# A change to a kernel

A Trainium2 kernel in raw Bass. Each change is traced through the code before it is run; then its result is given, and at the end why.

## The inputs

From the reference program:

~~~python
D_MODEL = 1024
BATCH = 1
SEQ = 1024
DEPTH = 1
CHUNK = 64
WINDOW = 128
WIN_CHUNKS = WINDOW // CHUNK
HEAD_DIM = 64
N_Q_HEADS = 8
N_KV_HEADS = 2
GQA_GROUP = N_Q_HEADS // N_KV_HEADS
ATTN_WIDTH = N_Q_HEADS * HEAD_DIM
KV_WIDTH = N_KV_HEADS * HEAD_DIM
ROPE_THETA = 10000.0
SSM_WIDTH = D_MODEL // 2
SSM_GROUP = 16
SSM_GROUPS = SSM_WIDTH // SSM_GROUP
SSM_STATE = 64
DT_MIN = 0.001
DT_MAX = 0.1
MEM_LEN = 256
X_HEADS = 4
X_HEAD_DIM = 128
X_WIDTH = X_HEADS * X_HEAD_DIM
N_BRANCH = 3
D_FF = 4 * D_MODEL
EPS = 1e-6
NEG_INF = -1e30
_IN_SIZES = [ATTN_WIDTH, KV_WIDTH, KV_WIDTH, SSM_WIDTH, X_WIDTH, N_BRANCH * D_MODEL]
_IN_SPLITS = [int(v) for v in np.cumsum(_IN_SIZES)[:-1]]
IN_COLS = int(sum(_IN_SIZES))
kernel_name = 'chunk_causal_hybrid_swa_s5_memxattn_block'
~~~

The reference program's inputs, by name, type and shape:

~~~text
x: float32 [1, 1024, 1024]
mem: float32 [1, 256, 1024]
positions: int32 [1, 1024]
g_mix_pre: float32 [1, 1024]
g_mix_post: float32 [1, 1024]
g_mem: float32 [1, 1024]
g_mlp_pre: float32 [1, 1024]
g_mlp_post: float32 [1, 1024]
sinks: float32 [1, 8]
w_in: float32 [1, 1024, 4864]
w_mem_kv: float32 [1, 1024, 1024]
ssm_A_re: float32 [1, 32, 64]
ssm_A_im: float32 [1, 32, 64]
ssm_log_dt: float32 [1, 32]
ssm_B_re: float32 [1, 32, 64, 16]
ssm_B_im: float32 [1, 32, 64, 16]
ssm_C_re: float32 [1, 32, 16, 64]
ssm_C_im: float32 [1, 32, 16, 64]
ssm_D: float32 [1, 512]
w_glu: float32 [1, 512, 1024]
w_branch_attn: float32 [1, 512, 1024]
w_branch_ssm: float32 [1, 512, 1024]
w_branch_mem: float32 [1, 512, 1024]
w_out: float32 [1, 1024, 1024]
w_up: float32 [1, 1024, 4096]
w_down: float32 [1, 4096, 1024]
~~~

## The kernel

This version passes the check below. Parts that the changes do not touch are left out, as marked.

~~~python
from contextlib import ExitStack, contextmanager
import numpy as np
import concourse.bass as bass
from concourse import mybir
P = 128
D = 1024
L = 1024
KT = D // P
NT = L // P
MEM = 256
HD = 64
CH = 64
NCH = L // CH
W512 = 512
BT = W512 // P
XH = 4
DFF = 4096
EPS = 1e-6
STEP = 8
NC8 = L // STEP
NPAIR = 16
SG = 16
ST = 64
RP = 4
C_V, C_U, C_QX, C_G = 640, 768, 1280, 1792
# ... lines 26 to 32 stand in the diff
          ("glu", 16), ("mergeM", 16), ("mergeS", 16), ("out", 28), ("upA", 4), ("mlp", 192)]
OUT_ORDER = ["w0", "w1", "w2", "h0", "w3", "h1", "w4", "h2", "w5", "h3", "w6", "h4", "w7", "h5", "h6", "h7"]
FIRST = {}
_n = 0
for _name, _count in STAGES:
    FIRST[_name] = _n
# ... lines 39 to 45 left out
        c = float(np.floor(value / 2.0 ** (e - bits + 1)) * 2.0 ** (e - bits + 1))
        out.append(c)
        value -= c
    return out + [float(np.float32(value))]
# ... lines 50 to 55 stand in the diff
def pv_event(g, part):
    if part < 2:
        return part if g == 0 else 2 + 3 * (g - 1) + part
    return 4 + 3 * g if g < 7 else 23
# ... lines 60 to 70 left out
def hybrid_layer(nc, a, out):
    f32, f32r, i32 = mybir.dt.float32, mybir.dt.float32r, mybir.dt.int32
    ALU, ACT, AX = mybir.AluOpType, mybir.ActivationFunctionType, mybir.AxisListType
    add, sub, mul = ALU.add, ALU.subtract, ALU.mult
    ctx = ExitStack()
    with ctx:
        def sb(name, shape, dt=f32, stack=ctx):
            return stack.enter_context(nc.sbuf_tensor(name, shape, dt))
        def sem(name):
            return ctx.enter_context(nc.semaphore(name))
# ... lines 81 to 94 left out
        ldt = sb("ldt", [NPAIR, 2])
        rho = sb("rho", [P, NPAIR])
        sb("pad", [P, 40])
        raw = sb("raw", [P, 2, UNIT])
        whi = sb("whi", [P, 2, UNIT], f32r)
        wlo = sb("wlo", [P, 2, UNIT], f32r)
        hThi = sb("hThi", [P, KT, L], f32r)
        hTlo = sb("hTlo", [P, KT, L], f32r)
        tok = sb("tok", [P, 4096])
        yst = sb("yst", [P, 4, 512])
        yst2 = yst[:, 0:2, :]
        second = yst[:, 2:4, :].rearrange("p a b -> p (a b)")
        cut = lambda lo, n: second[:, lo:lo + n]
        spar = cut(0, 48).rearrange("p (a k) -> p a k", a=3)
# ... lines 109 to 112 left out
        scr = sb("scr", [P, 2, 512])
        with ExitStack() as att:
            kmT = sb("kmT", [P, XH, MEM], f32, att)
            vm = sb("vm", [P, 2, W512], f32, att)
# ... lines 117 to 125 stand in the diff
                junk = ov("junk", [P, D])
            with overlay() as ov:
                prob = ov("prob", [P, 16, 512])
                pT = ov("pT", [P, 2, 2, 512])
# ... lines 130 to 132 left out
                with overlay() as ov2:
                    vwin = ov2("vwin", [P, NCH, P])
        with overlay() as ov:
            sB = ov("sB", [P, 2, NPAIR, SG])
# ... lines 137 to 143 left out
            wT = ov("wT", [P, 2, RP, P])
            uT = ov("uT", [P, 2 * RP, P])
            E = ov("E", [P, 2, RP, NC8])
            v5 = ov("v5", [P, 2, RP, NC8])
            z5 = ov("z5", [P, 2, RP, NC8])
            xs = ov("xs", [P, 2, RP, NC8])
            t1 = ov("t1", [P, 512])
            t2 = ov("t2", [P, 512])
            t3 = ov("t3", [P, 512])
            t4 = ov("t4", [P, 512])
        with overlay() as ov:
# ... lines 155 to 161 stand in the diff
        gl = [t[:, :, :, :].rearrange("p a b c -> p (a b) c") for t in (E, v5, z5, xs)]
        craw = z5[:, :, :, :].rearrange("p a r (d x) -> p a r d x", d=2)
        sload = scr[0:NPAIR, 0, 0:384].rearrange("p (a x) -> p a x", a=3)
        y_dram = nc.dram_tensor("y_scratch", (2, BT, P, L), f32, kind="Internal").ap()
        g_dram = nc.dram_tensor("gate_scratch", (3, KT, P, L), f32, kind="Internal").ap()
        x1_dram = nc.dram_tensor("x1_scratch", (L, D), f32, kind="Internal").ap()
        banks = [ctx.enter_context(nc.psum_tensor(f"bank{b}", [P, 512], f32)) for b in range(8)]
# ... lines 169 to 181 stand in the diff
        trig_arg, trig_done = sem("trig_arg"), sem("trig_done")
        x_exp, x_prob = sem("x_exp"), sem("x_prob")
        s_exp, s_prob, sink_arg, sink_exp = sem("s_exp"), sem("s_prob"), sem("sink_arg"), sem("sink_exp")
        turned, rope_done = sem("turned"), sem("rope_done")
        y_sent = [sem(f"y_sent{s}") for s in range(2)]
        g_sent = [sem(f"g_sent{s}") for s in range(2)]
        gate_in = [sem(f"gate_in{s}") for s in range(4)]
        y_loaded = [sem(f"y_loaded{s}") for s in range(4)]
        y_hi, y_lo = sem("y_hi"), sem("y_lo")
        s5_in, s5_small_in = sem("s5_in"), sem("s5_small_in")
        s5_near, s5_dt = sem("s5_near"), sem("s5_dt")
        s5_trig, s5_trig_done = sem("s5_trig"), sem("s5_trig_done")
        s5_x, s5_ca, s5_xs, s5_du, gelu_done = sem("s5_x"), sem("s5_ca"), sem("s5_xs"), sem("s5_du"), sem("gelu_done")
        acc_zero = sem("acc_zero")
        merged = sem("merged")
        m_hi, m_lo = sem("m_hi"), sem("m_lo")
        post_gains = sem("post_gains")
        x_back, x1_made, x1_sent, h2_made = [sem("x_back0"), sem("x_back1")], sem("x1_made"), sem("x1_sent"), sem("h2_made")
        sq_o, sq_x = sem("sq_o"), sem("sq_x")
        f_sq, f_hi, f_lo = sem("f_sq"), sem("f_hi"), sem("f_lo")
        sq_f = sem("sq_f")
        last_gain = sem("last_gain")
        x1_back = [sem(f"x1_back{s}") for s in range(3)]
        out_made, out_sent = sem("out_made"), [sem(f"out_sent{s}") for s in range(3)]
        chain = sem("chain")
        block = ctx.enter_context(nc.Block())
        def wait_free(eng, n, it=0, per=0):
            if n >= 8:
                eng.wait_ge(bank_free[n % 8], n // 8 + it * (per // 8))
        def wait_full(eng, n, it=0, per=0):
            eng.wait_ge(bank_full[n % 8], n // 8 + 1 + it * (per // 8))
        def wait_taken(eng, n, it=0, per=0):
            eng.wait_ge(bank_free[n % 8], n // 8 + 1 + it * (per // 8))
        def parts(u):
            if u in (U_OUT + 2, U_OUT + 3):
                h = slice(2 * (u - U_OUT - 2), 2 * (u - U_OUT - 2) + 2)
# ... lines 218 to 231 stand in the diff
            return (whi[:, u % 2, :].rearrange("p (k c) -> p k c", c=w), wlo[:, u % 2, :].rearrange("p (k c) -> p k c", c=w))
# ... lines 233 to 240 stand in the diff
                v = raw[:, u % 2, :].rearrange("p (k c) -> p k c", k=kt)
                s = src.rearrange("(k p) c -> p k c", p=P)
                h = kt // 2
                return [(v[:, 0:h, :], s[:, 0:h, :]), (v[:, h:kt, :], s[:, h:kt, :])]
# ... lines 245 to 253 stand in the diff
                u = U_Q + s
                v = raw[:, u % 2, :].rearrange("p (k i j c) -> p k i j c", k=KT, i=2, j=2)
                src = w_in[:, 0:512].rearrange("(k p) (j i c) -> p k i j c", p=P, j=2, c=HD)
                load(u, [(v[:, :, i, j, :], src[:, :, 2 * s + i, j, :]) for i in range(2) for j in range(2)])
            load(U_KV, cols(U_KV, w_in[:, 512:768]))
            gate = lambda i: load(U_GATE[i], cols(U_GATE[i], w_in[:, C_G + 256 * i:C_G + 256 * (i + 1)]))
            gate(0)
            for s in range(2):
                load(U_U + s, cols(U_U + s, w_in[512 * s:512 * s + 512, C_U:C_U + W512], BT))
# ... lines 263 to 269 left out
            for s in range(2):
                u = U_GLU + s
                v = raw[:, u % 2, :].rearrange("p (k h c) -> p k h c", k=BT, h=2)
                src = a["w_glu"][0].rearrange("(k p) (h c) -> p k h c", p=P, h=2)
# ... lines 274 to 285 left out
            for t in range(NT):
                sp.wait_ge(out_made, t + 1)
                if t < NT - 1:
                    sp.dma_start(out[0, t * P:(t + 1) * P, :], tok[:, (1 + t % 3) * D:(2 + t % 3) * D]).then_inc(out_sent[t % 3], 16)
            c = (1 + (NT - 1) % 3) * D
            sp.dma_start(out[0, (NT - 1) * P:, 0:512], tok[:, c:c + 512]).then_inc(out_sent[1], 16)
            sp.wait_ge(out_made, NT + 1)
            sp.dma_start(out[0, (NT - 1) * P:, 512:D], tok[:, c + 512:c + D]).then_inc(out_sent[1], 16)
            for s, count in enumerate((3, 4, 2)):
                sp.wait_ge(out_sent[s], 16 * count)
        @block.gpsimd
        def _(pool):
            g = nc.gpsimd
            g.memset(ident[:, :], 0.0).then_inc(consts, 1)
            g.memset(halfpi[:, :], float(np.float32(np.pi / 2))).then_inc(consts, 1)
            pool.wait_ge(consts, 2)
# ... lines 302 to 318 stand in the diff
            sk = a["sinks"][0].rearrange("(c h) -> h c", h=2)
            for h in range(2):
                g.dma_start(sinkb[64 * h:64 * h + 64, :], sk[h].partition_broadcast(64), allow_slow_non_contiguous=True).then_inc(sinks_in, 16)
            def gates_out(i):
# ... lines 323 to 326 left out
            for q in range(8):
                wait_taken(pool, FIRST["xpv"] + pv_event(q, 2))
# ... lines 329 to 340 left out
            g.dma_start(Dbc[:, :], a["ssm_D"][0].partition_broadcast(P)).then_inc(s5_in, 16)
            gates_out(2)
            pool.wait_ge(s5_in, 112)
            for r in range(4):
                for e in range(2):
                    wait_taken(pool, FIRST[f"s5a{r}"] + e)
                sl = uc[:, 8 * r:8 * r + 8, :, :]
                dd = Dbc[:, P * r:P * r + P].rearrange("p (g c) -> p g c", c=SG).unsqueeze(2).to_broadcast([P, 8, STEP, SG])
                g.tensor_tensor(sl, sl, dd, mul).then_inc(s5_du, 1)
                pool.wait_ge(s5_x, r + 1)
                for kind, odd, power in ((0, 0, 1), (0, 1, 0), (1, 0, 0)):
                    for ri in range(2):
                        dst = near[:, kind, ri, :, :].rearrange("p a (m j c) -> p a m j c", j=2, c=SG)[:, :, :, odd, :]
                        src = Xp[:, ri, :, (7 - power) * SG:(8 - power) * SG].unsqueeze(2).to_broadcast([P, RP, 4, SG])
                        g.tensor_copy(dst, src).then_inc(s5_near, 1)
                gates_out(3 + 2 * r)
                gates_out(4 + 2 * r)
            def y_piece(pc):
                if pc >= 4:
                    pool.wait_ge(y_lo, pc - 3)
                b, half, k = pc // 8, pc % 8 // 4, pc % 4
                g.dma_start(yst[:, k, :], y_dram[b, k, :, half * 512:half * 512 + 512]).then_inc(y_loaded[k], 16)
            def gate_back(i):
# ... lines 364 to 366 left out
                g.dma_start(tok[:, (i % 4) * L:(i % 4 + 1) * L], g_dram[b, i % 8]).then_inc(gate_in[i % 4], 16)
# ... lines 368 to 399 left out
            g.dma_start(tok[:, 0:D], a["g_mix_post"][0].partition_broadcast(P)).then_inc(post_gains, 16)
            pool.wait_ge(merged, 44)
            g.dma_start(tok[:, D:2 * D], a["g_mlp_pre"][0].partition_broadcast(P)).then_inc(post_gains, 16)
# ... lines 403 to 410 left out
            g.dma_start(tok[:, 0:D], a["g_mlp_post"][0].partition_broadcast(P)).then_inc(last_gain, 16)
# ... lines 412 to 415 left out
            def x1_load(t):
                g.dma_start(tok[:, (1 + t % 3) * D:(2 + t % 3) * D], x1_dram[t * P:(t + 1) * P, :]).then_inc(x1_back[t % 3], 16)
# ... lines 418 to 423 left out
        def _(act):
            A = nc.scalar
            def copy_out(n, dst, src=None):
                wait_full(act, n)
                A.activation(dst, banks[n % 8][:, :] if src is None else src, ACT.Copy).then_inc(bank_free[n % 8], 1)
            def square(idx):
# ... lines 430 to 483 stand in the diff
                    for m in range(4):
                        rows = slice(32 * m, 32 * m + 32)
                        ins = A.activation(sinT[rows, :], sinT[rows, :], ACT.Sin, scale=1.0 if m % 2 else -1.0)
                    ins.then_inc(trig_done, 1)
            act.wait_ge(s5_trig, 1)
            A.activation(small[:, 5, :], small[:, 5, :], ACT.Sin, scale=-1.0, bias=halfpi[:, 0:1]).then_inc(s5_trig_done, 1)
            A.activation(small[:, 4, :], small[:, 4, :], ACT.Sin).then_inc(s5_trig_done, 1)
            for e in range(16):
                wait_taken(act, FIRST["xsc"] + e)
                A.activation(prob[:, e, :], prob[:, e, :], ACT.Exp).then_inc(x_exp, 1)
            def turn(i):
                e = ROPE[i]
                src = qwin[:, e // 4, (e // 2) % 2, 8 * (e % 2):8 * (e % 2) + 8, :] if e < 8 else \
                    kT[:, 512 * (e % 2):512 * (e % 2) + 512].rearrange("p (n c) -> p n c", c=CH)
                dst = scr[:, i % 2, :].rearrange("p (n c) -> p n c", c=CH)
# ... lines 499 to 505 left out
            for s in range(2):
                n0 = FIRST["q"] + 4 * s
# ... lines 508 to 514 left out
            n0 = FIRST["kv"]
# ... lines 516 to 527 left out
            def gates(i, between=None):
                n0 = FIRST[f"g{i}"]
# ... lines 530 to 532 left out
                for gp in range(4 * i, 4 * i + 4):
# ... lines 534 to 537 left out
                    A.activation(scr[:, gp % 2, :], banks[n % 8][:, :], ACT.Sigmoid).then_inc(bank_free[n % 8], 1)
# ... lines 539 to 541 left out
            for e in range(16):
                act.wait_ge(sink_arg, e + 1)
                pe4 = prob[:, e, :].rearrange("p (s k) -> p s k", s=4)
                if e < 2:
                    A.activation(pe4[:, 0:2, 0:64], pe4[:, 0:2, 0:64], ACT.Exp)
                    A.activation(pe4[:, 2:4, :], pe4[:, 2:4, :], ACT.Exp).then_inc(s_exp, 1)
                else:
                    A.activation(prob[:, e, :], prob[:, e, :], ACT.Exp).then_inc(s_exp, 1)
            A.activation(sinkx[:, :, :], sinkx[:, :, :], ACT.Exp).then_inc(sink_exp, 1)
            n0 = FIRST["u"]
# ... lines 552 to 562 left out
            for ri in range(2):
                n = FIRST["spc"] + ri
                wait_full(act, n)
                src = banks[n % 8][:, :].rearrange("p (k g o) -> p g k o", g=2, o=SG)
                A.activation(cpk[0:64, ri, :, :], src[0:64, 0, :, :], ACT.Copy)
                A.activation(cpk[64:P, ri, :, :], src[64:P, 1, :, :], ACT.Copy).then_inc(bank_free[n % 8], 1)
            for r in range(4):
                n0 = FIRST[f"s5a{r}"]
# ... lines 571 to 575 left out
                for e in range(2):
                    n = FIRST[f"s5m{r}"] + e
                    wait_full(act, n)
                    for m in range(4):
                        rows = slice(32 * m, 32 * m + 32)
                        src = banks[n % 8][rows, :].rearrange("p (b x) -> p b x", b=4)[:, :, 0:P - 32 * m]
                        dst = Mt[rows, :, :].rearrange("p (q g) x -> p g q x", g=2)[:, e, :, 32 * m:P]
# ... lines 583 to 585 left out
            def y_piece(pc, hi):
                half, k = pc % 8 // 4, pc % 4
# ... lines 588 to 598 left out
            for e in range(8):
                n = FIRST["yg"] + e
                dst = hThi[:, e // 2, :].rearrange("p (c i) -> p i c", i=STEP)[:, 4 * (e % 2):4 * (e % 2) + 4, :]
# ... lines 602 to 609 left out
            for s in range(2):
                n0 = FIRST["glu"] + 8 * s
# ... lines 612 to 665 left out
            def mlp(it, first, last):
                if not first:
                    prep_hi(act, U_MLP + 1, FIRST["mlp"] - 1, it, 4, 24)
                for pc, (s, c, h) in enumerate(UP_FIRST if first else UP_LATER):
# ... lines 670 to 678 left out
                    A.activation(scr[:, pc % 2, :], banks[n % 8][:, :], ACT.Relu).then_inc(bank_free[n % 8], 1)
                    act.wait_ge(f_sq, it * 8 + pc + 1)
                    A.activation(yhi[:, 2 * s + c, h * 512:h * 512 + 512], yst[:, pc % 4, :], ACT.Copy).then_inc(f_hi, 1)
# ... lines 682 to 700 left out
        def _(dve):
# ... lines 702 to 719 left out
            def reduce_angle(x, k):
                do(V.tensor_scalar(k, x, float(np.float32(1 / (2 * np.pi))), MAGIC, mul, add))
                do(V.tensor_scalar(k, k, MAGIC, None, sub))
# ... lines 723 to 726 left out
            def cmul(o, x, y, t):
                mark(V.tensor_tensor(t[0], x[0], y[0], mul))
                mark(V.tensor_tensor(t[1], x[1], y[1], mul))
                mark(V.tensor_tensor(t[2], x[0], y[1], mul))
                mark(V.tensor_tensor(t[3], x[1], y[0], mul))
                settle()
# ... lines 733 to 740 stand in the diff
                dve.wait_ge(square_sum, 2 * pair + 2)
                mark(V.tensor_scalar(v, sumsq[:, c], 1.0 / D, EPS, mul, add))
                mark(V.tensor_scalar(nv, sumsq[:, c], -0.5 / D, -0.5 * EPS, mul, add))
                settle()
                do(V.tensor_scalar(y.bitcast(i32), v.bitcast(i32), -0.5, RSQRT_SEED, mul, add))
                for _ in range(3):
                    do(V.tensor_tensor(t, y, y, mul))
                    do(V.tensor_tensor(t, t, nv, mul))
                    do(V.scalar_tensor_tensor(out=y, in0=t, scalar=1.5, in1=y, op0=add, op1=mul))
            def norm_h(idx):
                if idx >= 2:
                    for e in range(2):
                        wait_full(dve, norm_event(idx - 2, e))
                if idx in (0, 2):
                    dve.wait_ge(gain2_in if idx else gains_in, 16)
                V.scalar_tensor_tensor(out=hst[:, idx % 2, :], in0=xtile(idx), scalar=rs[:, idx:idx + 1],
                                       in1=(gmem if idx < 2 else gpre)[:, :], op0=mul, op1=mul).then_inc(h_made, 1)
# ... lines 758 to 788 stand in the diff
            reduce_angle(sinT[:, :], cosT[:, :])
            dve.sem_inc(trig_arg, 1)
            sm = [small[:, k, :] for k in range(12)]
            def exp_exact(o, x, t):
# ... lines 793 to 795 left out
                do(V.tensor_scalar(k, k, MAGIC, None, sub))
# ... lines 797 to 807 left out
            wait_taken(dve, FIRST["spar"])
# ... lines 809 to 817 left out
            for e in range(16):
# ... lines 819 to 824 left out
                V.scalar_tensor_tensor(out=prob[:, e, :].rearrange("p (h m) -> p h m", h=2), in0=ps, scalar=XS,
                                       in1=m2.unsqueeze(2).to_broadcast([P, 2, MEM]), op0=mul, op1=sub).then_inc(bank_free[n % 8], 1)
            def x_normalise(e):
# ... lines 828 to 832 left out
                V.tensor_tensor(pe2, pe2, d2.unsqueeze(2).to_broadcast([P, 2, MEM]), mul).then_inc(x_prob, 1)
# ... lines 834 to 839 left out
            def rope(i):
                e = ROPE[i]
                half = slice((e % 2) * 512, (e % 2) * 512 + 512)
# ... lines 843 to 971 left out
            for r in range(4):
# ... lines 973 to 998 left out
                for e in range(2):
# ... lines 1000 to 1009 left out
                    dve.sem_inc(bank_free[n % 8], 1)
# ... lines 1011 to 1025 left out
                for e in range(2):
                    n = FIRST[f"s5y{r}"] + e
                    dst = uc[:, 8 * r:8 * r + 8, :, :].rearrange("p (q g) i o -> p g q (i o)", g=2)[:, e]
                    wait_full(dve, n)
                    V.tensor_tensor(dst, banks[n % 8][:, :].rearrange("p (q x) -> p q x", q=4), dst, add).then_inc(bank_free[n % 8], 1)
            prep_lo(dve, U_GATE[11] + 1)
            def y_piece(pc, hi, lo):
                half, k = pc % 8 // 4, pc % 4
                h = slice(half * 512, half * 512 + 512)
                dve.wait_ge(y_hi, pc + 1)
                V.tensor_tensor(lo[:, k, h], yst[:, k, :], hi[:, k, h].bitcast(f32), sub).then_inc(y_lo, 1)
            for pc in range(8):
                y_piece(pc, yhi, ylo)
# ... lines 1039 to 1045 stand in the diff
                for j in range(8):
                    n, d, h = FIRST["mergeA"] + 8 * s + j, 4 * s + j // 2, slice((j % 2) * 512, (j % 2) * 512 + 512)
                    if j % 2 == 0:
                        dve.wait_ge(gate_in[d % 4], 16 * (s + 1))
                    wait_full(dve, n)
                    V.tensor_tensor(acc[:, d, h], banks[n % 8][:, :], tok[:, (d % 4) * L + h.start:(d % 4) * L + h.stop], mul)\
                        .then_inc(merged, 1)
                    dve.wait_ge(merged, 8 * s + j + 1)
                    dve.sem_inc(bank_free[n % 8], 1)
                    if s:
                        y_piece(8 + j, hThi[:, 4:8, :], hTlo[:, 4:8, :])
            for s in range(2):
                prep_lo(dve, U_GLU + s + 1)
                for j in range(4):
# ... lines 1060 to 1063 left out
                    V.tensor_tensor(yst[:, j, :], banks[n % 8][:, :], scr[:, j % 2, :], mul).then_inc(bank_free[n % 8], 1)
                    dve.wait_ge(y_hi, 16 + 4 * s + j + 1)
                    V.tensor_tensor(ylo[:, 2 * s + j // 2, h], yst[:, j, :], yhi[:, 2 * s + j // 2, h].bitcast(f32), sub).then_inc(y_lo, 1)
            def m_lo_part(k):
                dve.wait_ge(m_hi, k + 1)
                V.tensor_tensor(hTlo[:, k, :], acc[:, k, :], hThi[:, k, :].bitcast(f32), sub).then_inc(m_lo, 1)
            for b, (stage, u) in enumerate((("mergeM", U_MERGE_M), ("mergeS", U_MERGE_S))):
                dve.wait_ge(merged, 16 * (b + 1))
                for s in range(2):
                    prep_lo(dve, u + s + 1)
                    for j in range(8):
# ... lines 1075 to 1078 left out
                        V.tensor_tensor(scr[:, j % 2, :], banks[n % 8][:, :], tok[:, (d % 4) * L + h.start:(d % 4) * L + h.stop], mul)\
                            .then_inc(bank_free[n % 8], 1)
# ... lines 1081 to 1098 left out
            def h2(t):
# ... lines 1100 to 1103 left out
                rstd(sumsq[:, 18 + t:19 + t])
                V.scalar_tensor_tensor(out=tok[:, (2 + t % 2) * D:(3 + t % 2) * D], in0=yx[:, t % 2, :], scalar=stat[:, 1:2],
                                       in1=tok[:, D:2 * D], op0=mul, op1=mul).then_inc(h2_made, 1)
            def h2_lo(t):
# ... lines 1108 to 1114 stand in the diff
            for step in OUT_ORDER[:-2]:
                t = int(step[1])
                if step[0] == "w":
                    if t == 7:
                        prep_lo(dve, U_MLP)
                        prep_lo(dve, U_MLP + 1)
# ... lines 1121 to 1128 left out
            def mlp(it, first, last):
                if not first:
                    prep_lo(dve, U_MLP + 1, it, 4)
                for pc, (s, c, hf) in enumerate(UP_FIRST if first else UP_LATER):
# ... lines 1133 to 1138 left out
                    V.tensor_tensor(yst[:, pc % 4, :], scr[:, pc % 2, :], scr[:, pc % 2, :], mul).then_inc(f_sq, 1)
                    dve.wait_ge(f_hi, it * 8 + pc + 1)
                    V.tensor_tensor(ylo[:, ct, h], yst[:, pc % 4, :], yhi[:, ct, h].bitcast(f32), sub).then_inc(f_lo, 1)
# ... lines 1142 to 1144 left out
                for s in range(2):
                    if s:
                        prep_lo(dve, U_MLP + 4, it, 4)
                    for t in range(NT):
# ... lines 1149 to 1153 left out
                        V.tensor_tensor(acc[:, t, h], banks[n % 8][:, :], acc[:, t, h], add).then_inc(bank_free[n % 8], 1)
# ... lines 1155 to 1181 left out
            for i, (t, s) in enumerate(LAST_DOWN):
                n, h = n_last + i, slice(s * 512, s * 512 + 512)
                wait_full(dve, n)
                V.tensor_tensor(acc[:, t, h], banks[n % 8][:, :], acc[:, t, h], add).then_inc(bank_free[n % 8], 1)
# ... lines 1186 to 1193 left out
        def _(pe):
            T = nc.tensor
            def product(dst, lhs, rhs, kt, start=True, stop=True, ready=None):
                for k in range(kt):
                    if ready:
                        ready(k)
                    for i, (p, q) in enumerate(((0, 0), (0, 1), (1, 0))):
                        ins = T.matmul(dst, lhs(k)[p], rhs(k)[q], start=start and k == 0 and i == 0,
# ... lines 1202 to 1210 stand in the diff
                    ins = T.transpose(banks[n % 8][:, i * P:i * P + P] if dsts is None else dsts[i], src, ident[:, :])
                ins.then_inc(bank_full[n % 8], 1)
            def norm_transposes(idx):
                pe.wait_ge(h_made, idx + 1)
                for e in range(2):
                    transposes(norm_event(idx, e), [hst[:, idx % 2, (4 * e + i) * P:(4 * e + i + 1) * P] for i in range(4)])
            hT = lambda sl: (lambda k: (hThi[:, k, sl], hTlo[:, k, sl]))
            half = lambda h: slice(h * 512, h * 512 + 512)
            pe.wait_ge(consts, 3)
            norm_transposes(0)
            norm_transposes(1)
# ... lines 1222 to 1244 stand in the diff
                for j in pieces:
                    n = n0 + j
# ... lines 1247 to 1266 stand in the diff
                for hh in range(2):
                    h = 2 * (e % 2) + hh
                    ins = T.matmul(banks[n % 8][:, hh * 256:hh * 256 + 256], tokq[:, h, (e // 2) * P:(e // 2 + 1) * P],
                                   kmT[:, h, :], start=True, stop=True)
                ins.then_inc(bank_full[n % 8], 1)
            for s in range(2):
                project(U_Q + s, FIRST["q"] + 4 * s)
            project(U_KV, FIRST["kv"])
# ... lines 1275 to 1281 left out
            for q in range(8):
# ... lines 1283 to 1285 left out
                for m in range(2):
                    wait_taken(pe, FIRST["xpv"] + pv_event(q, m))
# ... lines 1288 to 1291 left out
                ins.then_inc(bank_full[n % 8], 1)
            gates = lambda i, pieces=range(4): project(U_GATE[i], FIRST[f"g{i}"], pieces)
            def window_scores(first):
                for e in range(first, first + 8, 2):
                    for j in range(2):
                        wait_free(pe, score_event(e + j))
                    for sl in range(4):
                        ch, pair = e + sl // 2, sl % 2
                        k0, nk = (0, 64) if ch == 0 else (64 * (ch - 1), P)
                        for j in range(2):
# ... lines 1302 to 1304 left out
                            if sl == 3:
                                ins.then_inc(bank_full[score_event(e + j) % 8], 1)
# ... lines 1307 to 1317 left out
            for s in range(2):
                u = U_U + s
                unit(u)
                hi, lo = wviews(u, BT)
                for i in range(STEP):
# ... lines 1323 to 1327 left out
                    if s:
                        ins.then_inc(bank_full[n % 8], 1)
            gates(1)
            pe.wait_ge(s_prob, 16)
            for e in range(4):
                wait_taken(pe, FIRST["vwin"] + e)
# ... lines 1334 to 1360 left out
            for r in range(4):
                n0 = FIRST[f"s5a{r}"]
# ... lines 1363 to 1383 left out
                halves = [slice(64 * g, 64 * g + 64) for g in range(2)]
# ... lines 1385 to 1401 left out
                cols = [slice(pr * P, pr * P + P) for pr in range(RP)]
# ... lines 1403 to 1419 left out
            def branch(stage, first, rhs, pieces):
                for s in range(2):
                    unit(first + s)
                    hi, lo = wviews(first + s, BT)
# ... lines 1424 to 1433 left out
            for s in range(2):
                u = U_GLU + s
                unit(u)
                hi, lo = wviews(u, BT)
# ... lines 1438 to 1480 left out
            def mlp(it, first, last):
                for pc, (s, cc, hf) in enumerate(UP_FIRST if first else UP_LATER):
# ... lines 1483 to 1490 left out
                    hi, lo = wviews(u, KT)
# ... lines 1492 to 1494 left out
                for i, (t, s) in enumerate(down):
# ... lines 1496 to 1498 left out
                    hi, lo = wviews(U_MLP + 2 + s, BT)
# ... lines 1500 to 1530 left out
~~~

## The check

Each version is built for the chip and then run in the instruction-level simulator with its race detector on. The run must end, and the outputs must be finite and agree with the reference within bounds. A version can fail by a data race, a semaphore race, a deadlock, NaN or inf, wrong values, a read of memory that it has not written, or a refusal by the build. The simulator fills memory that was never written with NaN and refuses most reads of bytes that still belong to an earlier tile. The race detector takes semaphore waits and drains, with what follows from them, as order. Queue order serves between TensorE's matmuls and transposes, except in the row-tile case below; on another engine it does not order a compute instruction's write after an earlier compute instruction's read, whatever the distance. It also counts as data races, when nothing orders them, two engines on one PSUM bank and 32-partition quadrant, reads included; two matmuls from different row tiles of one tiling mode into one bank and quadrant; and two Pool instructions in which different Q7 cores both read or both write the same 16 partitions, the cores being counted from each operand's start partition. A wait on an engine's compute instruction covers its earlier compute instructions. Most reads of SBUF or PSUM bytes last written under another tensor's name are refused, padding included.

## Change 1, to the kernel above

~~~diff
--- before.py
+++ after.py
@@ -26,7 +26,7 @@
 UNIT = 2048
 U_MEM, U_QX, U_Q, U_KV, U_U, U_MERGE_A, U_GLU, U_MERGE_M, U_MERGE_S, U_OUT, U_MLP = 0, 4, 6, 8, 10, 23, 25, 27, 29, 31, 35
 U_GATE = [9, 12, 13] + list(range(14, 23))
-STAGES = [("front", 28), ("spar", 1), ("qx", 8), ("xsc", 16), ("q", 8), ("kv", 4), ("xpv", 24), ("ssc0", 8), ("g0", 4), ("vwin", 4),
+STAGES = [("front", 24), ("qx", 12), ("spar", 1), ("xsc", 16), ("q", 8), ("kv", 4), ("xpv", 24), ("ssc0", 8), ("g0", 4), ("vwin", 4),
           ("ssc1", 8), ("u", 8), ("g1", 4), ("spv", 24), ("g2", 4), ("spc", 2), ("s5a0", 6), ("g3", 4),
           ("s5m0", 2), ("g4", 4), ("s5y0", 2), ("s5a1", 6), ("g5", 4), ("s5m1", 2), ("g6", 4), ("s5y1", 2), ("s5a2", 6),
           ("g7", 4), ("s5m2", 2), ("g8", 4), ("s5y2", 2), ("s5a3", 6), ("g9", 4), ("s5m3", 2), ("g10", 4), ("s5y3", 2), ("g11", 4), ("yg", 8), ("mergeA", 16),
@@ -50,6 +50,12 @@
 TWO_PI = _chunks_of(2 * np.pi, 8, 4)
 LN2 = _chunks_of(np.log(2.0), 12, 2)
 PI_DOWN = float(np.float32(3.1415925))
+def mem_event(s, i):
+    return 4 + i if s == 0 else 2 + 6 * s + 3 * i
+def norm_event(idx, e):
+    return (2 * idx if idx < 2 else 3 * idx if idx < 8 else 3 * idx + 1) + e
+def qx_event(s, m):
+    return 32 + m if s else 24 + 3 * m if m < 2 else 28 + m
 def score_event(e):
     return FIRST[f"ssc{e // 8}"] + e % 8
 ROPE = [0, 2, 4, 6, 8, 1, 3, 5, 7, 9]
@@ -117,9 +123,8 @@
             kT = sb("kT", [P, L], f32, att)
             vT = sb("vT", [P, L], f32, att)
             with overlay() as ov:
-                mThi = ov("mThi", [P, KT, MEM], f32r)
-                mTlo = ov("mTlo", [P, KT, MEM], f32r)
-                xst = ov("xst", [P, 3, D])
+                memT = ov("memT", [P, KT, MEM])
+                xst = ov("xst", [P, 5, D])
                 hst = ov("hst", [P, 2, D])
                 gpre = ov("gpre", [P, D])
                 gmem = ov("gmem", [P, D])
@@ -155,7 +160,10 @@
             yhi = ov("yhi", [P, BT, L], f32r)
             ylo = ov("ylo", [P, BT, L], f32r)
             acc = ov("acc", [P, KT, L])
-        xtile = lambda idx: xst[:, idx % 7, :] if idx % 7 < 3 else tok[:, (idx % 7 - 3) * D:(idx % 7 - 2) * D]
+        xtile = lambda idx: xst[:, idx % 9, :] if idx % 9 < 5 else tok[:, (idx % 9 - 5) * D:(idx % 9 - 4) * D]
+        def mem_w(s):
+            halves = [kT[:, :], vT[:, :]] if s == 2 else                 [(raw[:, s, :] if s < 2 else yst[:, :, :].rearrange("p a b -> p (a b)"))[:, h * 1024:h * 1024 + 1024] for h in range(2)]
+            return [v.rearrange("p (k c) -> p k c", k=KT // 2) for v in halves]
         qwin = tok[:, :].rearrange("p (a n h c) -> p a h n c", a=2, n=NCH, h=2)
         qflat = tok[:, :].rearrange("p (a n x) -> p a n x", a=2, n=NCH)
         uc = tok[:, :].rearrange("p (g i c) -> p g i c", g=32, i=STEP)
@@ -169,13 +177,14 @@
         bank_full = [sem(f"bank_full{b}") for b in range(8)]
         bank_free = [sem(f"bank_free{b}") for b in range(8)]
         w_loaded = [sem(f"w_loaded{s}") for s in range(2)]
+        mem_w_in = [sem(f"mem_w_in{s}") for s in range(4)]
         w_hi, w_lo = sem("w_hi"), sem("w_lo")
         consts = sem("consts")
         gains_in, gain2_in = sem("gains_in"), sem("gain2_in")
         pos_in = sem("pos_in")
         sinks_in = sem("sinks_in")
         mem_in = [sem(f"mem_in{s}") for s in range(2)]
-        tile_in = [sem(f"tile_in{s}") for s in range(7)]
+        tile_in = [sem(f"tile_in{s}") for s in range(9)]
         square_sum = sem("square_sum")
         h_made = sem("h_made")
         split_hi = sem("split_hi")
@@ -218,14 +227,14 @@
                 return [y[:, h, :].rearrange("p a b -> p (a b)") for y in (yhi, ylo)]
             return [w[:, u % 2, :] for w in (whi, wlo)]
         def prep_hi(act, u, n_before, it=0, per=0, ev=0):
-            dmas = 2 * (u // 2 + 1) + (2 if u >= U_Q else 0)
+            dmas = 2 * ((u - U_QX) // 2 + 1) + (2 if u >= U_Q else 0)
             act.wait_ge(w_loaded[u % 2], 16 * dmas + it * (16 * per))
             if n_before is not None:
                 wait_full(act, n_before, it, ev)
             nc.scalar.activation(parts(u)[0], raw[:, u % 2, :], ACT.Copy).then_inc(w_hi, 1)
         def prep_lo(dve, u, it=0, per=0):
             hi, lo = parts(u)
-            dve.wait_ge(w_hi, u + 1 + it * per)
+            dve.wait_ge(w_hi, u + 1 - U_QX + it * per)
             nc.vector.tensor_tensor(lo, raw[:, u % 2, :], hi.bitcast(f32), sub).then_inc(w_lo, 1)
         def wviews(u, kt):
             w = UNIT // kt
@@ -233,8 +242,10 @@
         @block.sync
         def _(sp):
             def load(u, pieces, it=0, per=0):
-                if u >= 2:
-                    sp.wait_ge(w_lo, u - 1 + it * per)
+                if u in (U_QX, U_QX + 1):
+                    wait_full(sp, mem_event(u - U_QX, 1))
+                elif u > U_QX:
+                    sp.wait_ge(w_lo, u - 1 - U_QX + it * per)
                 for dst, src in pieces:
                     sp.dma_start(dst, src).then_inc(w_loaded[u % 2], 16)
             def cols(u, src, kt=KT):
@@ -245,9 +256,19 @@
             for idx in range(2):
                 sp.dma_start(xst[:, idx, :], a["mem"][0][idx * P:(idx + 1) * P, :]).then_inc(mem_in[idx], 16)
             sp.dma_start(gmem[:, :], a["g_mem"][0].partition_broadcast(P)).then_inc(gains_in, 16)
-            w_in = a["w_in"][0]
+            w_in, x = a["w_in"][0], a["x"][0]
+            def x_tile(idx):
+                if idx == 9:
+                    sp.wait_ge(h_made, 1)
+                sp.dma_start(xtile(idx), x[(idx - 2) * P:(idx - 1) * P, :]).then_inc(tile_in[idx % 9], 16)
             for s in range(4):
-                load(U_MEM + s, cols(U_MEM + s, a["w_mem_kv"][0][:, s * 256:(s + 1) * 256]))
+                src = a["w_mem_kv"][0][:, s * 256:(s + 1) * 256].rearrange("(k p) c -> p k c", p=P)
+                for h, v in enumerate(mem_w(s)):
+                    sp.dma_start(v, src[:, 4 * h:4 * h + 4, :]).then_inc(mem_w_in[s], 16)
+                for idx in (2 * s + 2, 2 * s + 3):
+                    x_tile(idx)
+                if s == 0:
+                    sp.dma_start(gpre[:, :], a["g_mix_pre"][0].partition_broadcast(P)).then_inc(gain2_in, 16)
             for s in range(2):
                 load(U_QX + s, cols(U_QX + s, w_in[:, C_QX + s * 256:C_QX + (s + 1) * 256]))
             for s in range(2):
@@ -302,17 +323,11 @@
             g.affine_select(out=ident[:, :], in_=ident[:, :], compare_op=ALU.not_equal, fill=1.0, base=0,
                             pattern=[[-1, P]], channel_multiplier=1).then_inc(consts, 1)
             x = a["x"][0]
-            pool.wait_ge(w_loaded[0], 32)
-            for idx in range(2, 10):
-                if idx >= 7:
-                    pool.wait_ge(h_made, idx - 6)
-                g.dma_start(xtile(idx), x[(idx - 2) * P:(idx - 1) * P, :]).then_inc(tile_in[idx % 7], 16)
-                if idx == 2:
-                    g.dma_start(gpre[:, :], a["g_mix_pre"][0].partition_broadcast(P)).then_inc(gain2_in, 16)
-                if idx == 3:
-                    for k, name in enumerate(("ssm_A_re", "ssm_A_im")):
-                        g.dma_start(sload[:, k, :], a[name][0].rearrange("(k g) p -> k (g p)", g=2)).then_inc(s5_small_in, 16)
-                    g.dma_start(ldt[:, :], a["ssm_log_dt"][0].rearrange("(k g) -> k g", g=2)).then_inc(s5_small_in, 16)
+            pool.wait_ge(tile_in[7], 16)
+            for k, name in enumerate(("ssm_A_re", "ssm_A_im")):
+                g.dma_start(sload[:, k, :], a[name][0].rearrange("(k g) p -> k (g p)", g=2)).then_inc(s5_small_in, 16)
+            g.dma_start(ldt[:, :], a["ssm_log_dt"][0].rearrange("(k g) -> k g", g=2)).then_inc(s5_small_in, 16)
+            wait_full(pool, mem_event(3, 1))
             g.dma_start(yst2[:, :, :].rearrange("p a b -> p (a b)").bitcast(i32),
                         a["positions"][0].partition_broadcast(P)).then_inc(pos_in, 16)
             g.dma_start(stat[:, 7:8], a["inv_freq"]).then_inc(pos_in, 16)
@@ -430,54 +445,53 @@
                 if idx < 2:
                     act.wait_ge(mem_in[idx], 16)
                 else:
-                    act.wait_ge(tile_in[idx % 7], 32 if idx == 9 else 16)
+                    act.wait_ge(tile_in[idx % 9], 16)
                 if idx:
                     act.wait_ge(square_sum, idx)
                 A.activation(junk[:, :], xtile(idx), ACT.Square, accum_out=sumsq[:, idx:idx + 1]).then_inc(square_sum, 1)
-            def norm_event(idx, e):
-                return FIRST["front"] + (2 * idx + e if idx < 2 else 6 + 6 * ((idx - 2) // 2) + 2 * ((idx - 2) % 2) + e)
             def norm_hi(idx):
                 for e in range(2):
                     n = norm_event(idx, e)
-                    dst = (mThi[:, 4 * e:4 * e + 4, idx * P:(idx + 1) * P] if idx < 2
-                           else hThi[:, 4 * e:4 * e + 4, (idx - 2) * P:(idx - 1) * P])
                     wait_full(act, n)
-                    A.activation(dst, banks[n % 8][:, :].rearrange("p (k t) -> p k t", k=4), ACT.Copy).then_inc(split_hi, 1)
+                    A.activation(hThi[:, 4 * e:4 * e + 4, (idx - 2) * P:(idx - 1) * P],
+                                 banks[n % 8][:, :].rearrange("p (k t) -> p k t", k=4), ACT.Copy).then_inc(split_hi, 1)
+            def memory(s, i):
+                n = mem_event(s, i)
+                dst = kmT[:, 2 * s + i, :] if s < 2 else vm[:, i, (s - 2) * 256:(s - 1) * 256]
+                copy_out(n, dst, banks[n % 8][:, 0:256])
+            tokq = tok[:, :].rearrange("p (i t) -> p i t", i=4)
             square(0)
             square(1)
-            prep_hi(act, 0, None)
-            norm_hi(0)
-            norm_hi(1)
-            square(2)
-            square(3)
-            prep_hi(act, 1, None)
-            square(4)
-            square(5)
-            for s in range(4):
-                n0 = FIRST["front"] + 4 + 6 * s
+            for e in range(2):
+                n = norm_event(0, e)
+                copy_out(n, memT[:, 4 * e:4 * e + 4, 0:P], banks[n % 8][:, :].rearrange("p (k t) -> p k t", k=4))
+            for idx in range(2, 6):
+                square(idx)
+            memory(0, 0)
+            memory(0, 1)
+            for s in range(1, 4):
                 for i in range(2):
-                    dst = kmT[:, 2 * s + i, :] if s < 2 else vm[:, i, (s - 2) * 256:(s - 1) * 256]
-                    copy_out(n0 + i, dst, banks[(n0 + i) % 8][:, 0:256])
-                prep_hi(act, s + 2, n0 + 1)
-                norm_hi(2 + 2 * s)
-                norm_hi(3 + 2 * s)
-                if s < 2:
-                    square(6 + 2 * s)
-                    square(7 + 2 * s)
-            tokq = tok[:, :].rearrange("p (i t) -> p i t", i=4)
+                    norm_hi(2 * s + i)
+                    if s < 3:
+                        square(4 + 2 * s + i)
+                    memory(s, i)
+            prep_hi(act, U_QX, None)
+            prep_hi(act, U_QX + 1, None)
+            for m in range(2):
+                copy_out(qx_event(0, m), tokq[:, m, 0:512])
+                norm_hi(8 + m)
             act.wait_ge(s5_small_in, 48)
             A.activation(sload[:, 2, :].rearrange("k (g p) -> k g p", g=2), ldt[:, :].unsqueeze(2).to_broadcast([NPAIR, 2, ST]),
                          ACT.Copy).then_inc(s5_dt, 1)
-            n = FIRST["spar"]
-            copy_out(n, spar[:, :, :].rearrange("p a b -> p (a b)"), banks[n % 8][:, 0:48])
-            for s in range(2):
-                n0 = FIRST["qx"] + 4 * s
+            for s in range(2):
                 if s:
-                    prep_hi(act, U_QX + s + 1, n0 - 1)
-                for i in range(2):
-                    for half in range(2):
-                        copy_out(n0 + 2 * i + half, tokq[:, 2 * s + i, half * 512:half * 512 + 512])
+                    prep_hi(act, U_QX + s + 1, qx_event(0, 3))
+                for m in range(0 if s else 2, 4):
+                    i, half = (m // 2, m % 2) if s else (m % 2, m // 2)
+                    copy_out(qx_event(s, m), tokq[:, 2 * s + i, half * 512:half * 512 + 512])
                 if s == 0:
+                    n = FIRST["spar"]
+                    copy_out(n, spar[:, :, :].rearrange("p a b -> p (a b)"), banks[n % 8][:, 0:48])
                     act.wait_ge(trig_arg, 1)
                     act.wait_ge(consts, 3)
                     A.activation(cosT[:, :], cosT[:, :], ACT.Sin, scale=-1.0, bias=halfpi[:, 0:1]).then_inc(trig_done, 1)
@@ -733,8 +747,6 @@
                 mark(V.tensor_tensor(o[0], t[0], t[1], sub))
                 mark(V.tensor_tensor(o[1], t[2], t[3], add))
                 settle()
-            def norm_event(idx, e):
-                return FIRST["front"] + (2 * idx + e if idx < 2 else 6 + 6 * ((idx - 2) // 2) + 2 * ((idx - 2) % 2) + e)
             def rstd2(pair):
                 c = slice(2 * pair, 2 * pair + 2)
                 y, v, nv, t = rs[:, c], stat[:, 0:2], stat[:, 2:4], stat[:, 4:6]
@@ -758,31 +770,31 @@
             def norm_lo(idx):
                 for e in range(2):
                     n = norm_event(idx, e)
-                    sl = (slice(None), slice(4 * e, 4 * e + 4), slice((idx % 2) * P, (idx % 2) * P + P) if idx < 2
-                          else slice((idx - 2) * P, (idx - 1) * P))
-                    hi, lo = (mThi, mTlo) if idx < 2 else (hThi, hTlo)
-                    dve.wait_ge(split_hi, 2 * idx + e + 1)
-                    V.tensor_tensor(lo[sl], banks[n % 8][:, :].rearrange("p (k t) -> p k t", k=4), hi[sl].bitcast(f32), sub)\
+                    sl = (slice(None), slice(4 * e, 4 * e + 4), slice((idx - 2) * P, (idx - 1) * P))
+                    dve.wait_ge(split_hi, 2 * (idx - 2) + e + 1)
+                    V.tensor_tensor(hTlo[sl], banks[n % 8][:, :].rearrange("p (k t) -> p k t", k=4), hThi[sl].bitcast(f32), sub)\
                         .then_inc(bank_free[n % 8], 1)
             rstd2(0)
             norm_h(0)
             norm_h(1)
-            prep_lo(dve, 0)
-            norm_lo(0)
-            norm_lo(1)
+            for e in range(2):
+                n = norm_event(1, e)
+                wait_full(dve, n)
+                V.tensor_copy(memT[:, 4 * e:4 * e + 4, P:2 * P], banks[n % 8][:, :].rearrange("p (k t) -> p k t", k=4))\
+                    .then_inc(bank_free[n % 8], 1)
             rstd2(1)
             norm_h(2)
             norm_h(3)
-            prep_lo(dve, 1)
-            for s in range(4):
-                if s < 3:
-                    rstd2(s + 2)
-                    norm_h(4 + 2 * s)
-                norm_lo(2 + 2 * s)
-                if s < 3:
-                    norm_h(5 + 2 * s)
-                norm_lo(3 + 2 * s)
-                prep_lo(dve, s + 2)
+            for idx in range(4, 10):
+                if idx % 2 == 0:
+                    rstd2(idx // 2)
+                norm_lo(idx - 2)
+                if idx == 9:
+                    prep_lo(dve, U_QX)
+                norm_h(idx)
+            prep_lo(dve, U_QX + 1)
+            norm_lo(8)
+            norm_lo(9)
             dve.wait_ge(pos_in, 32)
             dve.wait_ge(h_made, 10)
             do(V.tensor_scalar(sinT[:, :], yst2[:, :, :].rearrange("p a b -> p (a b)").bitcast(i32), stat[:, 7:8], None, mul))
@@ -1039,7 +1051,7 @@
             for e in range(8):
                 n = FIRST["yg"] + e
                 sl = [y[:, e // 2, :].rearrange("p (c i) -> p i c", i=STEP)[:, 4 * (e % 2):4 * (e % 2) + 4, :] for y in (hThi, hTlo)]
-                dve.wait_ge(split_hi, 20 + e + 1)
+                dve.wait_ge(split_hi, 16 + e + 1)
                 V.tensor_tensor(sl[1], banks[n % 8][:, :].rearrange("p (i c) -> p i c", i=4), sl[0].bitcast(f32), sub).then_inc(bank_free[n % 8], 1)
             for s in range(2):
                 prep_lo(dve, U_MERGE_A + s + 1)
@@ -1108,7 +1120,7 @@
                 for e in range(2):
                     n = out_event("h", t, e)
                     sl = (slice(None), slice(4 * e, 4 * e + 4), slice(t * P, (t + 1) * P))
-                    dve.wait_ge(split_hi, 28 + 2 * t + e + 1)
+                    dve.wait_ge(split_hi, 24 + 2 * t + e + 1)
                     V.tensor_tensor(hTlo[sl], banks[n % 8][:, :].rearrange("p (k t) -> p k t", k=4), hThi[sl].bitcast(f32), sub)\
                         .then_inc(bank_free[n % 8], 1)
             dve.wait_ge(post_gains, 32)
@@ -1202,9 +1214,7 @@
                                        stop=stop and k == kt - 1 and i == 2)
                 return ins
             def unit(u, it=0, per=0):
-                pe.wait_ge(w_lo, u + 1 + it * per)
-            def norm_event(idx, e):
-                return FIRST["front"] + (2 * idx + e if idx < 2 else 6 + 6 * ((idx - 2) // 2) + 2 * ((idx - 2) % 2) + e)
+                pe.wait_ge(w_lo, u + 1 - U_QX + it * per)
             def transposes(n, srcs, dsts=None):
                 wait_free(pe, n)
                 for i, src in enumerate(srcs):
@@ -1222,23 +1232,22 @@
             for idx in range(2):
                 for e in range(2):
                     wait_taken(pe, norm_event(idx, e))
-            for s in range(4):
-                n0 = FIRST["front"] + 4 + 6 * s
-                unit(s)
-                hi, lo = wviews(s, KT)
+            def memory(s, i):
+                pe.wait_ge(mem_w_in[s], 32)
+                n = mem_event(s, i)
+                w, c = mem_w(s), slice(i * P, i * P + P)
+                wait_free(pe, n)
+                for k in range(KT):
+                    wk = w[k // 4][:, k % 4, :]
+                    ins = T.matmul(banks[n % 8][:, 0:256], wk[:, c] if s < 2 else memT[:, k, c], memT[:, k, :] if s < 2 else wk,
+                                   start=k == 0, stop=k == KT - 1)
+                ins.then_inc(bank_full[n % 8], 1)
+            memory(0, 0)
+            memory(0, 1)
+            for s in range(1, 4):
                 for i in range(2):
-                    n = n0 + i
-                    c = slice(i * P, i * P + P)
-                    wait_free(pe, n)
-                    if s < 2:
-                        ins = product(banks[n % 8][:, 0:256], lambda k: (hi[:, k, c], lo[:, k, c]),
-                                      lambda k: (mThi[:, k, :], mTlo[:, k, :]), KT)
-                    else:
-                        ins = product(banks[n % 8][:, 0:256], lambda k: (mThi[:, k, c], mTlo[:, k, c]),
-                                      lambda k: (hi[:, k, :], lo[:, k, :]), KT)
-                    ins.then_inc(bank_full[n % 8], 1)
-                norm_transposes(2 + 2 * s)
-                norm_transposes(3 + 2 * s)
+                    norm_transposes(2 * s + i)
+                    memory(s, i)
             def project(u, n0, pieces=range(4)):
                 unit(u)
                 w = [v.rearrange("p k (i c) -> p k i c", i=2) for v in wviews(u, KT)]
@@ -1247,20 +1256,35 @@
                     wait_free(pe, n)
                     product(banks[n % 8][:, :], lambda k: (w[0][:, k, j // 2], w[1][:, k, j // 2]), hT(half(j % 2)), KT)\
                         .then_inc(bank_full[n % 8], 1)
+            def project_half(m):
+                n = qx_event(0, m)
+                w = [v.rearrange("p k (i c) -> p k i c", i=2) for v in wviews(U_QX, KT)]
+                wait_free(pe, n)
+                product(banks[n % 8][:, :], lambda k: (w[0][:, k, m % 2], w[1][:, k, m % 2]), hT(half(m // 2)), KT)\
+                    .then_inc(bank_full[n % 8], 1)
+            for idx in range(2, 6):
+                for e in range(2):
+                    wait_taken(pe, norm_event(idx, e))
+            unit(U_QX)
+            for m in range(2):
+                project_half(m)
+                norm_transposes(8 + m)
+            for idx in range(6, 10):
+                for e in range(2):
+                    wait_taken(pe, norm_event(idx, e))
+            for m in range(2, 4):
+                project_half(m)
             pe.wait_ge(s5_dt, 1)
             n = FIRST["spar"]
             wait_free(pe, n)
             for k in range(3):
                 ins = T.transpose(banks[n % 8][:, 16 * k:16 * k + 16], sload[:, k, :], ident[0:NPAIR, 0:NPAIR])
             ins.then_inc(bank_full[n % 8], 1)
-            for idx in range(2, 10):
-                for e in range(2):
-                    wait_taken(pe, norm_event(idx, e))
-            for s in range(2):
-                project(U_QX + s, FIRST["qx"] + 4 * s)
+            project(U_QX + 1, qx_event(1, 0))
             tokq = tok[:, :].rearrange("p (i t) -> p i t", i=4)
-            for n in range(FIRST["qx"], FIRST["qx"] + 8):
-                wait_taken(pe, n)
+            for s in range(2):
+                for m in range(4):
+                    wait_taken(pe, qx_event(s, m))
             for e in range(16):
                 n = FIRST["xsc"] + e
                 wait_free(pe, n)
~~~

### Trace

1. Diff inventory.
 - STAGES: front 28→24, qx 8→12, spar moved after qx.
 - New `mem_event`, `norm_event`, `qx_event`.
 - mThi/mTlo replaced by f32 `memT`; xst 3→5 tiles; `xtile` modulo 9; `mem_w(s)` in raw, kT+vT, yst.
 - New sems `mem_w_in[4]`, `tile_in[9]`. Counts of w_loaded, w_hi, w_lo rebased by U_QX=4.
 - x tiles and gpre move to sync. Pool waits on tile_in[7] and on event 23.
 - ACT, DVE, PE: front rewritten, QX half 0 interleaved with norms 8 and 9.
 - split_hi constants 20→16 and 28→24.

2. Event numbers. norm: 0,1 | 2,3 | 6,7 | 9,10 | 12,13 | 15,16 | 18,19 | 21,22 | 25,26 | 28,29. memory: 4,5 | 8,11 | 14,17 | 20,23. qx: 24,27,30,31 and 32..35; spar = 24+12 = 36. Together they are 0..36, each once. The old front+spar+qx was 37 and so is the new one, so FIRST["xsc"] and everything later keep their numbers.

3. Does PE issue in number order? Only spar (36) comes before 32..35. It is bank 4; 32..35 are banks 0..3. `wait_free(36)` asks bank_free[4] ≥ 4, meaning events 4, 12, 20, 28. No count is shared with 32..35, so the swap does no harm.

4. Space. Old: mThi+mTlo 16 KiB + xst 12 KiB. New: memT 8 KiB + xst 20 KiB. Both 28 KiB per partition.

5. Memory weights. s=0,1 use raw slots; s=2 uses kT and vT, 1024 floats each = 4×256; s=3 uses all 2048 floats of yst. Each half is one DMA, and PE waits `mem_w_in[s]` for 32, both full. Who touches these next?
 - raw 0: `load(U_QX)` waits full of event 5, after both reads. raw 1 waits event 11, bank_full[3] ≥ 2 (3, then 11).
 - kT/vT: next used for kv results, behind later PE work.
 - yst: Pool's position DMA goes behind `wait_full(pool, mem_event(3, 1))`. `spar` lies in the second half and ACT writes it after event 36 is full. Other `cut` views are in left-out lines 109-112; the uses of `small` that are printed come after this phase.

6. memT. ACT copies events 0,1 to columns 0:128; DVE copies 2,3 to 128:256 after wait_full. Both increment bank_free, and PE waits taken for all four before `memory(0, 0)`. Operands are both f32, K=128, 256 columns in one bank, start at k=0. s<2 gives kmT[:,2s+i], s≥2 gives vm; shapes agree with the destinations.

7. x tiles. idx 2..4 go to xst 2..4, 5..8 to tok slots 0..3, 9 to xst 0. `if idx == 9: sp.wait_ge(h_made, 1)`: norm_h(0) has read mem tile 0, and rstd2(0) waited square_sum 2, so ACT's read is also over. tile_in[0] gets only idx 9, so 16 is right. h_made 1 needs only DMAs issued earlier on sync, so no cycle arises. DVE reads x tiles only after the pair's square_sum, whose ACT instructions waited the DMA. gpre is waited through gain2_in at idx 2.

8. Suspicion: ACT writes tokq over x tiles still being read. `copy_out(qx_event(0, 0), tokq[:, 0, 0:512])` hits tile 5, m=1 hits tile 6. It waits event 24; PE issued that after norm_transposes(7), which waited h_made ≥ 8. So norm_h(5..7) are done, and rstd2 waited squares through 7. Events 30..35 follow h_made 10, which covers tiles 7 and 8. Closed by `pe.wait_ge(h_made, idx + 1)`.

9. Halves. half(0) needs tokens 0..511 = idx 2..5, for which PE waits taken; half(1) waits idx 6..9. While PE reads 0..511, norm_hi(8) writes 768..895 and norm_hi(9) 896..1023: disjoint. Weight column m%2 and half m//2 match ACT's `(m % 2, m // 2)`; m=0,1 land in half 0 of tokq 0 and 1.

10. Preparation counts. u=4: w_loaded[0] ≥ 2·1·16 = 32. u=6: 2·2+2 = 6 DMAs, and 2+4 were issued. u=7: 6 again. w_hi and w_lo begin at 1 for u=4; load(6) waits w_lo ≥ 1, unit(5) ≥ 2. whi slots 0 and 1 are fresh, so None is right for u=4,5. u=6 waits event 31, the last product of u=4. Direct uses in left-out lines cannot be seen.

11. Deadlock walk.
 - DVE idx 4: rstd2(2) needs squares 4,5, which ACT does before memory(0,0). norm_lo(2) needs norm_hi(2), split_hi 1,2.
 - DVE idx 6: squares 6,7 need ACT past norm_hi(3) and event 8 (bank 0, freed by event 0's copy).
 - DVE idx 8: square 9 sits after norm_hi(5), events 15,16, needing h_made 6 (done) and banks 7 and 0 freed by norm_lo(2) and memory(1,0).
 - DVE idx 9: norm_lo(7) needs 21,22 (h_made 8 done; bank 5 from norm_lo(4), bank 6 from memory(2,0)). prep_lo(4) needs ACT past event 23, bank 7 from norm_lo(5). PE gets there without norm_h(9).
 - PE 24 needs bank 0 from norm_lo(5); 26 and 27 need norm_lo(6); 29 and 30 need norm_lo(7). ACT's norm_hi(8) waits transposes needing h_made 9, already made. Event 33 needs norm_lo(8).
 - spar waits s5_dt, which ACT gives after norm_hi(9); PE has then nothing ACT still needs. trig_arg follows pos_in, which needs event 23. All advance.

12. PSUM sharing and scratch. In norm banks of idx ≥ 2 DVE reads only after split_hi ≥ 2(idx−2)+e+1, raised by ACT's read. PE refills a bank only after bank_free. The Trainium skill's bank × quadrant rule is met. hst slots wait on both full events of idx−2; junk and sumsq are serialised by `act.wait_ge(square_sum, idx)`, with square calls in order 0..9.

13. Later counts. norm_hi now adds 2·8 = 16; yg gives 16+e+1; after its 8 the output part starts at 24. Both constants match. `wait_taken(dve, FIRST["spar"])` is bank_free[4] ≥ 5, the fifth event there.

14. sload. Removing Pool's w_loaded wait leaves scr with no earlier user among the printed lines. ACT waits 48 for three DMAs; PE reads behind s5_dt.

15. Weighing. Nothing found fails. The riskiest new access is the s=3 weight in yst, shared with positions and spar, closed by `wait_full(pool, mem_event(3, 1))` and event 36. What remains is the unseen cut views and left-out counts. A pass is forecast.

Verdict before the run: it passes the check (chance of passing: 86 in 100).

### Result

The version passed the check. It also gave the right result on a Trainium2 chip.

## Why change 1 passed

A near version failed with a semaphore race:

~~~text
SemaphoreRace: PE (I-4359) waits for semaphore $116 w_loaded0 >= 32, which can be met by SP (I-55) (incremented it to 16), SP (I-56) (incremented it to 32) and also by SP (I-64) (incremented it to 48), SP (I-65) (incremented it to 64): on hardware the wait may pass after either.
~~~

From that version to this one:

~~~diff
--- before.py
+++ after.py
@@ -178,4 +178,5 @@
         bank_free = [sem(f"bank_free{b}") for b in range(8)]
         w_loaded = [sem(f"w_loaded{s}") for s in range(2)]
+        mem_w_in = [sem(f"mem_w_in{s}") for s in range(4)]
         w_hi, w_lo = sem("w_hi"), sem("w_lo")
         consts = sem("consts")
@@ -227,5 +228,5 @@
             return [w[:, u % 2, :] for w in (whi, wlo)]
         def prep_hi(act, u, n_before, it=0, per=0, ev=0):
-            dmas = 2 * (u // 2 + 1) + (2 if u >= U_Q else 0)
+            dmas = 2 * ((u - U_QX) // 2 + 1) + (2 if u >= U_Q else 0)
             act.wait_ge(w_loaded[u % 2], 16 * dmas + it * (16 * per))
             if n_before is not None:
@@ -263,5 +264,6 @@
             for s in range(4):
                 src = a["w_mem_kv"][0][:, s * 256:(s + 1) * 256].rearrange("(k p) c -> p k c", p=P)
-                load(U_MEM + s, [(v, src[:, 4 * h:4 * h + 4, :]) for h, v in enumerate(mem_w(s))])
+                for h, v in enumerate(mem_w(s)):
+                    sp.dma_start(v, src[:, 4 * h:4 * h + 4, :]).then_inc(mem_w_in[s], 16)
                 for idx in (2 * s + 2, 2 * s + 3):
                     x_tile(idx)
@@ -1232,5 +1234,5 @@
                     wait_taken(pe, norm_event(idx, e))
             def memory(s, i):
-                pe.wait_ge(w_loaded[s % 2], 32 * (s // 2 + 1))
+                pe.wait_ge(mem_w_in[s], 32)
                 n = mem_event(s, i)
                 w, c = mem_w(s), slice(i * P, i * P + P)
~~~

The easiest place to break is the memory weights' completion count. The four weight units have four separate destinations (two `raw` slots, `kT` with `vT`, and `yst`), so sync issues them with no buffer wait between them. DMAs in flight finish in any order, and only a full increment shows that the data has landed (DMA skill page). Here `mem_w_in = [sem(f"mem_w_in{s}") for s in range(4)]` gives each unit its own semaphore. Unit s adds 16 twice, and `pe.wait_ge(mem_w_in[s], 32)` can be met only by both halves of that unit.

The near version counted units 0 and 2 on `w_loaded[0]` and waited `32 * (s // 2 + 1)`. Its `load` had no wait for these units. The message shows the outcome: the wait for 32 "can be met by" I-55 and I-56, and also by I-64 and I-65. Counted in sync's issue order (two weight halves, two x tiles, `gpre`, two halves of unit 1, two x tiles), the latter are the two halves of unit 2, so PE could read a weight half that had not landed.

Moving these DMAs off `w_loaded` also makes `dmas = 2 * ((u - U_QX) // 2 + 1)` right: 32 for `U_QX`. The loads of `U_QX` and `U_QX + 1`, now the first on `w_loaded`, wait for event 5 or 11 before they overwrite `raw`, and later loads are spaced by `w_lo`.

The trace in hindsight. The forecast was right. Step 5 decided it: "Each half is one DMA, and PE waits `mem_w_in[s]` for 32, both full". It states the count but does not say that one shared semaphore would let another unit's DMA fill it; the closing step ranks `yst` as the riskiest access instead. Step 10 recounts the rebased `w_loaded` values correctly: 32, then 96 for six DMAs. Steps 5, 10 and 14 rest partly on left-out lines (the `cut` views, other `whi` uses, earlier `scr` users). The pass in the simulator settles those doubts for its checks, and the chip run gave the right result.

To carry over. When DMAs to separate buffers lose the wait that spaced them, check that every increment a wait does not count is ordered after that wait or after the increments it counts; where one is not, give each in-flight unit its own semaphore and recount the thresholds of the semaphore they left.
